# A change to a kernel

A Trainium2 kernel in Tile. Each change is traced through the code before it is run; then its result is given, and at the end why.

## The inputs

From the reference program:

~~~python
D_MODEL = 2048
BATCH = 1
SEQ = 512
DEPTH = 2
N_MIXERS = 2
ROPE_THETA = 500000.0
NORM_EPS = 1e-6
BLOCK = 128
POS_OFFSET_MAX = 1024
NEG_INF = -1e30
MLA_HEADS = 16
MLA_Q_RANK = 512
MLA_KV_RANK = 512
MLA_NOPE = 128
MLA_ROPE = 64
MLA_V = 128
MLA_WIDTH = MLA_HEADS * MLA_V
MLA_IN = MLA_Q_RANK + MLA_KV_RANK + MLA_ROPE + MLA_WIDTH
SWA_Q_HEADS = 32
SWA_KV_HEADS = 4
SWA_GROUP = SWA_Q_HEADS // SWA_KV_HEADS
SWA_HEAD_DIM = 64
SWA_WINDOW = 128
SWA_ROPE_DIM = SWA_HEAD_DIM // 4
SWA_WIDTH = SWA_Q_HEADS * SWA_HEAD_DIM
SWA_KV_WIDTH = SWA_KV_HEADS * SWA_HEAD_DIM
SWA_IN = SWA_WIDTH + 2 * SWA_KV_WIDTH + SWA_WIDTH
N_MLA = (DEPTH + 1) // 2
N_SWA = DEPTH // 2
DEPTH_2 = 1
CHUNK = 64
D_MIX = D_MODEL
SB_WIDTH = D_MIX // 2
LRU_WIDTH = D_MIX - SB_WIDTH
SB_HEAD_DIM = 128
SB_HEADS = SB_WIDTH // SB_HEAD_DIM
LRU_BLOCKS = 8
LRU_BLOCK_DIM = LRU_WIDTH // LRU_BLOCKS
CONV_WIDTH = 4
LRU_C = 8.0
Q_BLOCK = 128
EPS = 1e-6
D_IN = 4 * SB_WIDTH + 2 * LRU_WIDTH
def setup_inputs(seed=0):
    out = dict(first_inputs(seed))
    for name, value in second_inputs(seed + 1).items():
        if name != "x":
            out[name + "_2"] = value
    return out
def setup_inputs(seed=0):
    import zlib
    import numpy as np
    out = dict(_drawn_inputs(seed))
    spreads = {}
    factors = {'layer_norm': 3.785,
     'mla_q_norm': 8.0,
     'mla_kv_norm': 7.579,
     'swa_sinks': 6.419,
     'norm_gain_2': 5.326,
     'q_norm_gain_2': 8.0,
     'k_norm_gain_2': 8.0,
     'conv_b_2': 9.647,
     'lru_b_a_2': 64.0,
     'lru_b_x_2': 64.0}
    for name, (base, spread) in spreads.items():
        noise = np.random.default_rng([zlib.crc32(name.encode()), seed]).standard_normal(out[name].shape)
        drawn = base * np.exp(spread * noise) if base else spread * noise
        out[name] = __import__('jax').numpy.asarray(drawn.astype(out[name].dtype))
    for name, factor in factors.items():
        out[name] = (out[name] * factor).astype(out[name].dtype)
    return out
~~~

## The kernel

This version passes the check below. Parts that the changes do not touch are left out, as marked.

~~~python
import math
import numpy as np
import concourse.bass as bass
import concourse.tile as tile
from concourse import mybir
F32 = mybir.dt.float32
F32R = mybir.dt.float32r
BF16 = mybir.dt.bfloat16
I32 = mybir.dt.int32
AF = mybir.ActivationFunctionType
ALU = mybir.AluOpType
AX = mybir.AxisListType
PSUM = bass.MemoryType.PSUM
DRAM = bass.MemoryType.DRAM
P = 128
S = 512
D = 2048
KT = D // P
NB = S // P
EPS = 1e-6
NEG = -1e30
THETA = 500000.0
V_G1, V_G2, V_GF, V_G3 = 0, 16, 32, 48
V_QN, V_KVN = 64, 68
V_QG, V_KG = 72, 73
V_CW, V_CB, V_BA, V_BX, V_LAM = 74, 106, 114, 122, 130
V_SINK = 138
NV = 170
C_ID, C_MASK, C_TRI, C_F1, C_F2 = 0, 128, 384, 512, 513
NC = 514
N_CHUNK = {"1": 110, "2": 104, "3": 130}
def r(start, n):
    return list(range(start, start + n))
def mla_rope_cols(g):
    a = [192 * (4 * g + h) + 128 + d for h in range(4) for d in range(32)]
    b = [c + 32 for c in a]
    return a, b
def swa_group_cols(base, heads, n0):
    hs = [n0 + h for h in range(heads)]
    cols = [base + 64 * h + d for h in hs for d in range(8)]
    cols += [base + 64 * h + 8 + d for h in hs for d in range(8)]
    cols += [base + 64 * h + 16 + d for h in hs for d in range(48)]
    return cols
class Prog:
    def __init__(self, tc, io):
        self.tc = tc
        self.nc = tc.nc
        self.io = io
        self.specs = {"1": [], "2": [], "3": []}
    def chunk(self, layer, blocks):
        nc = self.nc
        spec = self.specs[layer]
        raw = self.wraw.tile([P, 1024], F32, tag="raw", name="wraw")
        nc.sync.dma_start(out=raw, in_=self.io["w" + layer][len(spec)])
        spec.append(blocks)
        parts = []
        for s in range(2):
            sl = slice(512 * s, 512 * s + 512)
            hi = self.whi.tile([P, 512], F32R, tag="hi", name="whi")
            lo = self.wlo.tile([P, 512], F32R, tag="lo", name="wlo")
            nc.scalar.copy(hi, raw[:, sl])
            nc.vector.tensor_sub(lo, raw[:, sl], hi.bitcast(F32))
            parts.append((hi, lo))
        def sub(i, n=P):
            c = i * n
            hi, lo = parts[c // 512]
            c %= 512
            return hi[:, c:c + n], lo[:, c:c + n]
        return sub
    def mm3(self, ps, w, x, start, stop):
        nc = self.nc
        nc.tensor.matmul(ps, w[0], x[0], start=start, stop=False)
        nc.tensor.matmul(ps, w[0], x[1], start=False, stop=False)
        nc.tensor.matmul(ps, w[1], x[0], start=False, stop=stop)
    def mm3s(self, ps, x, w, start, stop, **kw):
        nc = self.nc
        first = nc.tensor.matmul(ps, x[0], w[0], start=start, stop=False, **kw)
        nc.tensor.matmul(ps, x[0], w[1], start=False, stop=False, **kw)
        nc.tensor.matmul(ps, x[1], w[0], start=False, stop=stop, **kw)
        return first
    def proj(self, layer, src, cols, x, ps, order=range(KT)):
        n = len(x)
        for c in range(n // 8):
            sub = self.chunk(layer, [(src, order[8 * c + k], cols) for k in range(8)])
            for k in range(8):
                kk = 8 * c + k
                self.mm3(ps, sub(k), x[kk], kk == 0, kk == n - 1)
    def group_chunk(self, layer, src, colss, order, c):
        n = 8 // len(colss)
        return self.chunk(layer, [(src, order[n * c + k], cols) for k in range(n) for cols in colss])
    def group(self, layer, src, colss, x, pss, order=range(KT), pre=()):
        nm = len(colss)
        n = 8 // nm
        for c in range(KT // n):
            sub = pre[c] if c < len(pre) else self.group_chunk(layer, src, colss, order, c)
            for k in range(n):
                kk = n * c + k
                for m in range(nm):
                    self.mm3(pss[m], sub(nm * k + m), x[kk], kk == 0, kk == KT - 1)
    def split(self, pool, src, tag, name, shape=(P, S), eng=None):
        nc = self.nc
        h = pool.tile(list(shape), F32R, tag=tag + "h", name=name + "_h")
        l = pool.tile(list(shape), F32R, tag=tag + "l", name=name + "_l")
        nc.scalar.copy(h, src)
        (eng or nc.vector).tensor_sub(l, src, h.bitcast(F32))
        return h, l
    def rsqrt(self, pool, m, out):
        nc = self.nc
        y0 = pool.tile([P, S], F32, tag="rs0", name="rs0")
        t = pool.tile([P, S], F32, tag="rs1", name="rs1")
        self.act(y0, m, AF.Ln)
        self.act(y0, y0, AF.Exp, scale=-0.5)
        nc.vector.tensor_mul(t, y0, y0)
        nc.vector.tensor_mul(t, t, m)
        nc.vector.tensor_scalar(t, t, -0.5, 1.5, op0=ALU.mult, op1=ALU.add)
        nc.vector.tensor_mul(out, y0, t)
    def colsum(self, ps, sq):
        h = self.ep.tile([P, S], F32R, tag="rs0", name="csh")
        l = self.ep.tile([P, S], F32R, tag="rs1", name="csl")
        self.nc.scalar.copy(h, sq)
        self.nc.vector.tensor_sub(l, sq, h.bitcast(F32))
        self.nc.tensor.matmul(ps, self.ones, h, start=True, stop=False)
        self.nc.tensor.matmul(ps, self.ones, l, start=False, stop=True)
    def build(self, stop=99):
        self.first = None
        tc, nc, io = self.tc, self.nc, self.io
        def pool(name, bufs=1, side="left", space=None):
            kw = {} if space is None else {"space": space}
            p = tc.alloc_tile_pool(name=name, bufs=bufs, side=side, reuse_waits="tile", **kw)
            return p
# ... lines 131 to 136 left out
        vec = self.vec = cp.tile([P, NV], F32, name="vec")
        cst = self.cst = cp.tile([P, NC], F32, name="cst")
# ... lines 139 to 142 left out
        self.ones = cp.tile([P, P], F32R, name="ones")
        one = ep.tile([P, P], F32, tag="sq", name="one")
        nc.gpsimd.memset(one, 1.0)
        nc.vector.tensor_copy(self.ones, one)
        self.identb = cp.tile([P, P], BF16, name="identb")
        self.maskb = cp.tile([P, 2 * P], BF16, name="maskb")
        nc.vector.tensor_copy(self.identb, self.ident)
        nc.vector.tensor_copy(self.maskb, cst[:, C_MASK:C_MASK + 2 * P])
        self.x2d = dr.tile([KT, P, S], F32, name="x2d")
        self.ylru = dr.tile([8, P, S], F32, name="ylru")
        self.x3d = dr.tile([KT, P, S], F32, name="x3d")
# ... lines 154 to 162 left out
    def trig(self, pool, freq):
        nc, ep = self.nc, self.ep
        cos = pool.tile([P, S], F32, name="cos")
        sin = pool.tile([P, S], F32, name="sin")
        posi = ep.tile([P, S], I32, tag="sg", name="posi", bufs=2)
        nc.sync.dma_start(out=posi, in_=self.io["pos"])
        ang = ep.tile([P, S], F32, tag="rs0", name="ang")
        nc.vector.tensor_copy(ang, posi)
        nc.vector.tensor_scalar(ang, ang, freq, None, op0=ALU.mult)
        n = ep.tile([P, S], F32, tag="rs1", name="tn")
        magic = 1.5 * 2.0 ** 23
        nc.vector.tensor_scalar(n, ang, 1.0 / (2.0 * math.pi), magic, op0=ALU.mult, op1=ALU.add)
        nc.vector.tensor_scalar(n, n, -magic, None, op0=ALU.add)
        c1 = 6.28125
        c2 = float(np.float32(math.floor((2.0 * math.pi - c1) * 2.0 ** 20) / 2.0 ** 20))
        c3 = float(np.float32(2.0 * math.pi - c1 - c2))
        for c in (c1, c2, c3):
            nc.vector.scalar_tensor_tensor(ang, n, -c, ang, op0=ALU.mult, op1=ALU.add)
        lim = float(np.float32(3.1415925))
        nc.vector.tensor_scalar(ang, ang, lim, -lim, op0=ALU.min, op1=ALU.max)
        nc.scalar.activation(sin, ang, AF.Sin)
        nc.scalar.activation(ang, ang, AF.Abs)
        nc.scalar.activation(cos, ang, AF.Sin, scale=-1.0, bias=self.halfpi)
        return cos, sin
    def behind(self, later, first):
        nosync = mybir.DependencyInfo(mybir.DependencyClass.NoSync, mybir.DependencyReason.DATA)
        self.tc.add_manual_dep(later.ins, first.ins.name, nosync, reason="table set order")
    def table_set(self, last):
        pre = self.nc.scalar.preload_act_table_set("natural_log_exp_and_others")
        for x in last:
            self.behind(pre, x)
        return pre
    def act(self, *args, **kw):
        i = self.nc.scalar.activation(*args, **kw)
        if self.first is not None:
            self.behind(i, self.first)
        return i
    def gate(self, yp, m, ps, scale_row, y=None, sig=False):
        nc = self.nc
        if y is None:
            y = yp.tile([P, S], F32, tag=f"y{m}", name=f"y{m}")
        sg = self.ep.tile([P, S], F32, tag="sg", name="sg", bufs=2)
        nc.vector.tensor_mul(y, ps, scale_row)
        act = self.act(sg, y, AF.Sigmoid)
        nc.gpsimd.tensor_mul(y, y, sg)
        return (y, act) if sig else y
    def layer1(self, pool, stop):
        tc, nc, io = self.tc, self.nc, self.io
        vec, cst, cp, ep = self.vec, self.cst, self.cp, self.ep
        self.halfpi = cp.tile([P, 1], F32, name="halfpi")
# ... lines 213 to 218 left out
        ps = tc.alloc_tile_pool(name="ps1", bufs=2, space=PSUM, reuse_waits="tile")
        xg, pre = [], []
        acc = rows.tile([P, S], F32, tag="acc", name="acc1")
        ckv_cols = [r(512 + P * m, P) for m in range(4)]
        for k in range(KT):
            xt = ep.tile([P, S], F32, tag="xt", name="xt", bufs=2)
# ... lines 225 to 229 left out
        cos, sin = self.trig(cpool, cst[:, C_F1:C_F1 + 1])
        def psj():
            return ps.tile([P, S], F32, tag="pj", name="pj", bufs=3)
        def pss():
            return ps.tile([P, S], F32, tag="s", name="s", bufs=2)
        W = "mla_w_in"
        rstd1 = rows.tile([P, S], F32, tag="rstd", name="rstd1")
        m1 = early.tile([P, S], F32, tag="m1", name="m1")
        cn = {}
        for nm, base, gcol in (("kv", 512, V_KVN), ("q", 0, V_QN)):
# ... lines 240 to 243 left out
            cacc = early.tile([P, S], F32, tag="cacc", name="cacc" + nm)
            for m in range(4):
# ... lines 246 to 250 left out
                cr = early.tile([P, S], F32, tag=f"cr{m}", name=f"cr{nm}{m}")
# ... lines 252 to 262 left out
            mc = early.tile([P, S], F32, tag="mc", name="mc")
            nc.vector.scalar_tensor_tensor(mc, sb, 1.0 / 512, m1, op0=ALU.mult, op1=ALU.add)
            sc = early.tile([P, S], F32, tag="sc", name="sc")
# ... lines 266 to 273 left out
        kr = ep.tile([P, S], F32, tag="sg", name="kr", bufs=2)
        nc.vector.tensor_mul(kr, b, rstd1)
        krt = ep.tile([P, S], F32, tag="rs0", name="krt")
# ... lines 277 to 280 left out
        krk = cpool.tile([P, S], F32R, name="krk")
        krl = cpool.tile([64, S], F32R, name="krl")
# ... lines 283 to 285 left out
        Y = []
# ... lines 287 to 292 left out
        tp = pool("l1t", 2)
        qk = {}
        V = {}
        QR = {}
        def do_v(g):
# ... lines 298 to 300 left out
            for t in range(NB):
# ... lines 302 to 306 left out
                h = tp.tile([P, S], F32R, tag="vh", name="vh", bufs=6)
                l = tp.tile([P, S], F32R, tag="vl", name="vl", bufs=6)
# ... lines 309 to 311 left out
        def do_qr(g):
# ... lines 313 to 320 left out
            for i, (ba, bb, op) in enumerate(((b1, b2, ALU.subtract), (b2, b1, ALU.add))):
                t1 = ep.tile([P, S], F32, tag="rs0", name="t1")
                t2 = ep.tile([P, S], F32, tag="rs1", name="t2")
# ... lines 324 to 327 left out
            for h in range(4):
                q = tp.tile([P, S], F32R, tag="QR", name="QR", bufs=6)
# ... lines 330 to 334 left out
        def do_qk(h):
            sub = self.chunk("1", [("mla_w_uq", k, r(192 * h, P)) for k in range(4)] + [("mla_w_ukv", k, r(256 * h, P)) for k in range(4)])
            out = []
            for i, nm in enumerate(("q", "kv")):
# ... lines 339 to 341 left out
                hi = tp.tile([P, S], F32R, tag=f"qk{i}h", name=f"qk{i}h", bufs=3)
                lo = tp.tile([P, S], F32R, tag=f"qk{i}l", name=f"qk{i}l", bufs=3)
                nc.scalar.copy(hi, b)
                nc.vector.tensor_sub(lo, b, hi.bitcast(F32))
                out.append((hi, lo))
            qk[h] = out
        scale = 192.0 ** -0.5
        def scores(h):
            q, k = qk.pop(h)
            qr = QR.pop(h)
            ps_ = []
            for i in range(NB):
                n = P * (i + 1)
                qs = slice(P * i, n)
                sb = pss()
                so = sb[:, 0:n]
                nc.tensor.matmul(so, q[0][:, qs], k[0][:, 0:n], start=True, stop=False)
                nc.tensor.matmul(so, q[0][:, qs], k[1][:, 0:n], start=False, stop=False)
                nc.tensor.matmul(so, q[1][:, qs], k[0][:, 0:n], start=False, stop=False)
                nc.tensor.matmul(so, qr[:, qs], krk[:, 0:n], start=False, stop=False)
                nc.tensor.matmul(so, qr[0:64, qs], krl[:, 0:n], start=False, stop=False)
                nc.tensor.matmul(sb[:, qs], self.identb, self.maskb[:, P:2 * P], start=False, stop=True)
                st = ep.tile([P, 4], F32, tag="st", name="st", bufs=8)
                nc.vector.tensor_reduce(st[:, 0:1], so, axis=AX.X, op=ALU.max)
                nc.vector.tensor_scalar(st[:, 1:2], st[:, 0:1], -scale, None, op0=ALU.mult)
                pt = tp.tile([P, n], F32, tag=f"p{i}", name=f"p{i}")
                nc.scalar.activation(pt, so, AF.Exp, bias=st[:, 1:2], scale=scale, accum_out=st[:, 2:3])
                nc.vector.reciprocal(st[:, 3:4], st[:, 2:3])
                nc.vector.tensor_scalar(pt, pt, st[:, 3:4], None, op0=ALU.mult)
                ps_.append(pt)
            return ps_
        def values(h, ps_):
            o = ps.tile([P, S], F32, tag="o", name="o", bufs=1)
            for j in range(NB):
                n = P * (NB - j)
                tb = ps.tile([P, S], F32, tag="t", name="t", bufs=2)
                for i in range(j, NB):
                    nc.tensor.transpose(tb[:, P * (i - j):P * (i - j) + P], ps_[i][:, P * j:P * j + P], self.ident)
                ph = tp.tile([P, S], F32R, tag="pth", name="pth")
                pl = tp.tile([P, S], F32R, tag="ptl", name="ptl")
                nc.scalar.copy(ph[:, 0:n], tb[:, 0:n])
                nc.vector.tensor_sub(pl[:, 0:n], tb[:, 0:n], ph[:, 0:n].bitcast(F32))
                vh, vl = V[h // 4][j]
                hc = slice(P * (h % 4), P * (h % 4) + P)
                self.mm3(o[:, P * j:S], (vh[:, hc], vl[:, hc]), (ph[:, 0:n], pl[:, 0:n]), j == 0, j == NB - 1)
            nc.vector.tensor_mul(Y[h], o, Y[h])
# ... lines 388 to 393 left out
        for h in range(16):
            nxt = scores(h + 1) if h + 1 < 16 else None
            values(h, ps_)
            ps_ = nxt
            if h % 4 == 0 and h < 12:
                do_qr(h // 4 + 1)
            if h % 4 == 1 and h < 12:
                do_v(h // 4 + 1)
            if h + 3 < 16:
# ... lines 403 to 405 left out
        ysp = pool("l1y", 1, side="right")
        ys = [self.split(ysp, Y[h], f"ys{h}", f"ys{h}") for h in range(16)]
        yp.release()
        xgp = self.xgp = pool("l2x", 1)
        acc = rows.tile([P, S], F32, tag="acc", name="acc2")
        xg = []
        def evac(m, b):
            xr = ep.tile([P, S], F32, tag="xt", name="xr", bufs=2)
            nc.sync.dma_start(out=xr, in_=io["xt"][m])
            nc.vector.tensor_add(xr, xr, b)
            nc.sync.dma_start(out=self.x2d[m], in_=xr)
            xg.append(self.xsplit(xgp, m, xr, vec[:, V_G2 + m:V_G2 + m + 1]))
            self.sqsum(acc, m, xr)
        self.outproj("1", "mla_w_out", ys, psj, [psj(), psj()], evac)
        ysp.release()
        ps.release()
        self.xg2, self.acc2 = xg, acc
    def rope16(self, f, half, cos, sin):
        nc, ep = self.nc, self.ep
        t = ep.tile([P, S], F32, tag="rs0", name="rt")
        u = ep.tile([P, S], F32, tag="rs1", name="ru")
        h2 = 2 * half
        nc.vector.tensor_mul(t[0:h2], f[0:h2], cos[0:h2])
        nc.vector.tensor_mul(u[0:half], f[half:h2], sin[half:h2])
        nc.vector.tensor_mul(u[half:h2], f[0:half], sin[0:half])
        nc.vector.tensor_sub(f[0:half], t[0:half], u[0:half])
        nc.vector.tensor_add(f[half:h2], t[half:h2], u[half:h2])
    def rcols(self, ps, pool, row, name):
        nc = self.nc
        for t in range(NB):
            nc.tensor.transpose(ps[:, P * t:P * t + P], row[:, P * t:P * t + P], self.ident)
        col = pool.tile([P, NB], F32, name=name)
        nc.vector.tensor_copy(col, ps.rearrange("p (t c) -> p t c", t=NB)[:, :, 0])
        return col
    def head_rows(self, heads, h):
        out = []
        for d0, c0, n in ((0, 8 * h, 8), (8, 8 * heads + 8 * h, 8), (16, 16 * heads + 48 * h, 48)):
            while n:
                m = min(n, P - c0 % P)
                out.append((d0, c0 // P, c0 % P, m))
                d0, c0, n = d0 + m, c0 + m, n - m
        return out
    def layer2(self, pool, stop):
        tc, nc, io = self.tc, self.nc, self.io
        vec, cst, cp, ep, rows = self.vec, self.cst, self.cp, self.ep, self.rows
        xg = self.xg2
        W = "swa_w_in"
        yp = pool("l2yp", 1, side="right")
        tp = pool("l2t", 1, side="right")
        ps = tc.alloc_tile_pool(name="ps2", bufs=2, space=PSUM, reuse_waits="tile")
        def psj():
            return ps.tile([P, S], F32, tag="pj", name="pj", bufs=2)
        def pss():
            return ps.tile([P, S], F32, tag="s", name="s", bufs=2)
        banks = [psj(), psj(), pss(), pss()]
        self.group("2", W, [r(2560 + P * m, P) for m in range(4)], xg, banks)
        Y = []
        for m in range(4):
            Y.append(yp.tile([P, S], F32, tag=f"y{m}", name=f"y{m}"))
            nc.scalar.copy(Y[m], banks[m])
        rstd = rows.tile([P, S], F32, tag="rstd", name="rstd2")
        m2 = ep.tile([P, S], F32, tag="sq", name="m2")
# ... lines 468 to 470 left out
        self.rsqrt(ep, m2, rstd)
        cos, sin = self.trig(tp, cst[:, C_F2:C_F2 + 1])
        nsink = tp.tile([P, 32], F32, name="nsink")
        nc.vector.tensor_scalar(nsink, vec[:, V_SINK:V_SINK + 32], -1.0, None, op0=ALU.mult)
        def evac(b, rope):
            f = ep.tile([P, S], F32, tag="sg", name="qf", bufs=2)
            nc.vector.tensor_mul(f, b, rstd)
            if rope:
                self.rope16(f, rope, cos, sin)
            return self.split(tp, f, "qs", "qs")
        def gather(out, p0, src, heads, h, only):
            for d0, t, r0, n in self.head_rows(heads, h):
                if t == only:
                    nc.gpsimd.dma_start(out=out[p0 + d0:p0 + d0 + n].bitcast(F32), in_=src[r0:r0 + n].bitcast(F32))
        kcols = swa_group_cols(2048, 4, 0)
        KK = [tp.tile([P, S], F32R, name=f"kk{g}") for g in range(4)]
        KL = [tp.tile([P, S], F32R, name=f"kl{g}") for g in range(2)]
        for t in range(2):
            b = psj()
            self.proj("2", W, kcols[P * t:P * t + P], xg, b)
            hi, lo = evac(b, 32 if t == 0 else 0)
            for g in range(4):
                gather(KK[g], 0, hi, 4, g, t)
                gather(KK[g], 64, hi, 4, g, t)
                gather(KL[g // 2], 64 * (g % 2), lo, 4, g, t)
        for m in range(4):
            self.gate(yp, m, Y[m], rstd, Y[m])
        rcol = self.rcols(pss(), tp, rstd, "rcol2")
        banks = [psj(), psj(), pss(), pss()]
        for c in range(4):
            sub = self.chunk("2", [(W, 4 * c + k, r(2304, 256)) for k in range(4)])
            for k in range(4):
                kk = 4 * c + k
                for t in range(NB):
                    x = (xg[kk][0][:, P * t:P * t + P], xg[kk][1][:, P * t:P * t + P])
                    self.mm3s(banks[t][:, 0:256], x, sub(k, 256), kk == 0, kk == KT - 1)
        V = []
        for t in range(NB):
            h = tp.tile([P, 256], F32R, name=f"v2h{t}")
            l = tp.tile([P, 256], F32R, name=f"v2l{t}")
            nc.scalar.activation(h, banks[t][:, 0:256], AF.Copy, scale=rcol[:, t:t + 1])
            nc.vector.scalar_tensor_tensor(l, banks[t][:, 0:256], rcol[:, t:t + 1], h.bitcast(F32), op0=ALU.mult, op1=ALU.subtract)
            V.append((h, l))
        for m in range(4, 12):
            b = psj()
            self.proj("2", W, r(2560 + P * m, P), xg, b)
            Y.append(self.gate(yp, m, b, rstd))
        for m in range(12, KT):
            Y.append(yp.tile([P, S], F32, tag=f"y{m}", name=f"y{m}"))
        def late_gate(m):
            b = psj()
            self.proj("2", W, r(2560 + P * m, P), xg, b)
            gx = ep.tile([P, S], F32, tag="rs0", name="gx")
            sg = ep.tile([P, S], F32, tag="rs1", name="sgl")
            nc.vector.tensor_mul(gx, b, rstd)
            nc.scalar.activation(sg, gx, AF.Sigmoid)
            nc.gpsimd.tensor_mul(gx, gx, sg)
            return gx
        QS = {}
        def do_q(g, t):
            for h in range(8):
                if any(x[1] == t for x in self.head_rows(8, h)) and 8 * g + h not in QS:
                    QS[8 * g + h] = tp.tile([P, S], F32R, tag="QS", name="QS", bufs=10)
            qcols = swa_group_cols(0, 8, 8 * g)
            b = psj()
            self.proj("2", W, qcols[P * t:P * t + P], xg, b)
            hi, lo = evac(b, 64 if t == 0 else 0)
            hr = 64 * (g % 2)
            for h in range(8):
                if 8 * g + h in QS:
                    gather(QS[8 * g + h], hr, hi, 8, h, t)
                    gather(QS[8 * g + h], 64 - hr, lo, 8, h, t)
        gx = {}
        def attn(m):
            g = m // 4
            hr = 64 * (g % 2)
            kk, kl = KK[g], KL[g // 2]
            sink = vec[:, V_SINK + 2 * m:V_SINK + 2 * m + 2]
            pr = {}
            o = [None, None]
            def scores(i):
                q = (QS[2 * m], QS[2 * m + 1])
                w = P if i == 0 else 2 * P
                qs = slice(P * i, P * i + P)
                ks = slice(P * (i + 1) - w, P * (i + 1))
                sb = pss()
                s3 = sb[:, 0:2 * w].rearrange("p (a w) -> p a w", a=2)
                for a in range(2):
                    so = sb[:, a * w:a * w + w]
                    nc.tensor.matmul(so, q[a][:, qs], kk[:, ks], start=a == 0, stop=False, skip_group_check=True)
                    nc.tensor.matmul(so, q[a][hr:hr + 64, qs], kl[hr:hr + 64, ks], start=False, stop=False, skip_group_check=True)
                nc.tensor.matmul(s3, self.identb, self.maskb[:, None, 2 * P - w:2 * P].to_broadcast([P, 2, w]), start=False, stop=True, skip_group_check=True)
                st = ep.tile([P, 10], F32, tag="st", name="st", bufs=8)
                mx, nm, l, es, rl = (st[:, 2 * c:2 * c + 2] for c in range(5))
                nc.vector.tensor_reduce(mx, s3, axis=AX.X, op=ALU.max)
                nc.vector.scalar_tensor_tensor(nm, mx, -0.125, nsink[:, 2 * m:2 * m + 2], op0=ALU.mult, op1=ALU.min)
                nc.vector.tensor_add(es, sink, nm)
                nc.scalar.activation(es, es, AF.Exp)
                p = tp.tile([P, 2, w], F32, tag="p", name="p", bufs=4)
                for a in range(2):
                    nc.scalar.activation(p[:, a], s3[:, a], AF.Exp, scale=0.125, bias=nm[:, a:a + 1], accum_out=l[:, a:a + 1])
                nc.vector.tensor_add(l, l, es)
                nc.vector.reciprocal(rl, l)
                for a in range(2):
                    nc.vector.tensor_scalar(p[:, a], p[:, a], rl[:, a:a + 1], None, op0=ALU.mult)
                pr[i] = p
            def values(j):
                tb = ps.tile([P, S], F32, tag="t", name="t", bufs=2)
                w = pr[j].shape[2]
                for a in range(2):
                    nc.tensor.transpose(tb[:, P * a:P * a + P], pr[j][:, a, w - P:w], self.ident)
                    if j < NB - 1:
                        nc.tensor.transpose(tb[:, 256 + P * a:256 + P * a + P], pr[j + 1][:, a, 0:P], self.ident)
                n = 512 if j < NB - 1 else 256
                ph = tp.tile([P, S], F32R, tag="pth", name="pth", bufs=2)
                pl = tp.tile([P, S], F32R, tag="ptl", name="ptl", bufs=2)
                nc.scalar.copy(ph[:, 0:n], tb[:, 0:n])
                nc.vector.tensor_sub(pl[:, 0:n], tb[:, 0:n], ph[:, 0:n].bitcast(F32))
                vh, vl = V[j]
                c = slice(64 * g, 64 * g + 64)
                parts = {0: [(0, 0, 0, 512, True)], 1: [(0, 256, 0, 256, False), (1, 0, 256, 256, True)],
                         2: [(1, 0, 0, 512, False)], 3: [(1, 256, 0, 256, False)]}[j]
                for bank, c0, s0, n, start in parts:
                    if o[bank] is None:
                        o[bank] = ps.tile([P, S], F32, tag="o", name="o", bufs=2)
                    oo = o[bank][0:64, c0:c0 + n]
                    for i, (vv, pp) in enumerate(((vh, ph), (vh, pl), (vl, ph))):
                        nc.tensor.matmul(oo, vv[:, c], pp[:, s0:s0 + n], start=start and i == 0, stop=i == 2, skip_group_check=True)
            def finish(bank):
                if m >= 12 and bank == 0:
                    gx[m] = late_gate(m)
                for a in range(2):
                    y = Y[m][64 * a:64 * a + 64, 256 * bank:256 * bank + 256].rearrange("p (b c) -> p b c", b=2)
                    oo = o[bank][0:64].rearrange("p (b a c) -> p b a c", b=2, a=2)[:, :, a]
                    if m < 12:
                        nc.vector.tensor_mul(y, oo, y)
                    else:
                        g3 = gx[m][64 * a:64 * a + 64, 256 * bank:256 * bank + 256].rearrange("p (b c) -> p b c", b=2)
                        nc.vector.tensor_mul(y, oo, g3)
            def step(j):
                values(j)
                if j % 2:
                    finish(j // 2)
            return [lambda i=i: scores(i) for i in range(NB)], [lambda j=j: step(j) for j in range(NB)]
        order = (1, 2, 3, 0)
        for t in order:
            do_q(0, t)
        items = [attn(m) for m in range(KT)]
        sc = [f for it in items for f in it[0]]
        va = [f for it in items for f in it[1]]
        done = 0
        for n in range(4 * KT):
            while done < min(4 * KT, n + 3):
                sc[done]()
                done += 1
            va[n]()
            if n % 4 == 1 and n // 16 < 3:
                do_q(n // 16 + 1, order[n // 4 % 4])
        self.xgp.release()
        ysp = pool("l2y", 1)
        ys = [self.split(ysp, Y[h], f"ys{h}", f"ys{h}") for h in range(16)]
        tp.release()
        yp.release()
        rows3 = self.rows3 = pool("rows3", 1, side="right")
        xgp = self.xgp = pool("l3x", 1, side="right")
        gg = rows3.tile([P, KT], F32, name="gg")
        nc.vector.tensor_mul(gg, vec[:, V_GF:V_GF + KT], vec[:, V_G3:V_G3 + KT])
        acc = rows.tile([P, S], F32, tag="acc", name="acc3")
        accf = rows3.tile([P, S], F32, tag="accf", name="accf")
        xg = []
        def evac2(m, b):
            xr = ep.tile([P, S], F32, tag="xt", name="xr", bufs=2)
            nc.sync.dma_start(out=xr, in_=self.x2d[m])
            nc.vector.tensor_add(xr, xr, b)
            nc.sync.dma_start(out=self.x3d[m], in_=xr)
            xg.append(self.xsplit(xgp, m, xr, gg[:, m:m + 1]))
            self.sqsum(acc, m, xr)
            self.sqsum(accf, m, xr, vec[:, V_GF + m:V_GF + m + 1])
        self.outproj("2", "swa_w_out", ys, psj, [psj(), psj()], evac2)
        ysp.release()
        ps.release()
        self.xg3, self.acc3, self.accf = xg, acc, accf
    def layer3(self, pool, stop):
        tc, nc, io = self.tc, self.nc, self.io
        vec, cst, cp, ep, rows3 = self.vec, self.cst, self.cp, self.ep, self.rows3
        xg = self.xg3
        W = "w_in_2"
        yp = pool("l3yp", 1)
        lp = pool("l3l", 1)
        ps = tc.alloc_tile_pool(name="ps3", bufs=2, space=PSUM, reuse_waits="tile")
        def psj():
            return ps.tile([P, S], F32, tag="pj", name="pj", bufs=2)
        def pss():
            return ps.tile([P, S], F32, tag="s", name="s", bufs=4)
        Y = [None] * KT
        xr4 = [lp.tile([P, S + 3], F32, tag="xl", name="xl", bufs=4) for m in range(4)]
        banks = [psj(), psj(), pss(), pss()]
        self.group("3", W, [r(4096 + P * m, P) for m in range(4)], xg, banks)
        for m in range(4):
            nc.scalar.copy(xr4[m][:, 3:S + 3], banks[m])
        rstdf = rows3.tile([P, S], F32, tag="rstdf", name="rstdf")
        rstd = rows3.tile([P, S], F32, tag="rstd", name="rstd3")
        mt = rows3.tile([P, S], F32, tag="mt", name="mt")
        mf = ep.tile([P, S], F32, tag="sq", name="mf")
# ... lines 675 to 686 left out
        c4 = rows3.tile([P, 8], F32, name="c4")
        lt = rows3.tile([P, 8], F32, name="lt")
# ... lines 689 to 697 left out
        def lru_a(g, xl, b):
            nc.gpsimd.memset(xl[:, 0:3], 0.0)
            nc.vector.tensor_mul(xl[:, 3:S + 3], b, rstd)
            xc = lp.tile([P, S], F32, tag="xc", name="xc", bufs=2)
            cw = [vec[:, V_CW + 8 * i + g:V_CW + 8 * i + g + 1] for i in range(4)]
            nc.vector.tensor_scalar(xc, xl[:, 3:S + 3], cw[3], vec[:, V_CB + g:V_CB + g + 1], op0=ALU.mult, op1=ALU.add)
            for i in range(3):
                nc.vector.scalar_tensor_tensor(xc, xl[:, i:i + S], cw[i], xc, op0=ALU.mult, op1=ALU.add)
            return xc, self.split(lp, xc, "xcs", "xcs")
        def lru_g(g, xc, xs):
            if g % 4 == 0:
# ... lines 709 to 713 left out
            u = lp.tile([P, S], F32, name=f"lu{g}")
            v = lp.tile([P, S], F32, name=f"lv{g}")
# ... lines 716 to 720 left out
        def lru_r(g):
            y0 = lp.tile([P, S], F32, name=f"lr{g}")
            nc.gpsimd.tensor_scalar(y0, U[g], 1e-18, None, op0=ALU.max)
            self.act(y0, y0, AF.Ln)
            last.append(self.act(y0, y0, AF.Exp, scale=-0.5))
            R0[g] = y0
        def lru_b(g):
            u, v, y0 = U[g], VV[g], R0[g]
            t = lp.tile([P, S], F32, tag="lt", name="lt", bufs=2)
            rec = lp.tile([P, S], F32, tag="lrec", name="lrec", bufs=2)
# ... lines 731 to 742 left out
        def gate_pre(m, col):
            b = psj()
            self.proj("3", W, r(col, P), xg, b)
            return b
        def sb_gate(m):
            b = psj()
            self.proj("3", W, r(3072 + P * m, P), xg, b)
            Y[m], sig = self.gate(yp, m, b, rstd, sig=True)
            last.append(sig)
        def lru_gate(m):
            b = psj()
            self.proj("3", W, r(5120 + P * m, P), xg, b)
            gx = ep.tile([P, S], F32, tag="xt", name="gx", bufs=2)
            sg = ep.tile([P, S], F32, tag="sg", name="sg", bufs=2)
            nc.vector.tensor_mul(gx, b, rstd)
            last.append(self.act(sg, gx, AF.Sigmoid))
            nc.gpsimd.tensor_mul(gx, gx, sg)
            nc.gpsimd.tensor_mul(Y[8 + m], Y[8 + m], gx)
            nc.gpsimd.dma_start(out=self.ylru[m], in_=Y[8 + m])
        xs, bs = {}, {}
        for g in range(8):
# ... lines 764 to 767 left out
            else:
                xl = lp.tile([P, S + 3], F32, tag="xl", name="xl", bufs=4)
# ... lines 770 to 785 left out
        tp = pool("l3t", 1)
        tri = tp.tile([P, P], F32R, name="tri")
        nones = tp.tile([P, P], F32R, name="nones")
        nc.vector.tensor_copy(tri, cst[:, C_TRI:C_TRI + P])
        nc.vector.tensor_scalar(nones, self.ones.bitcast(F32), -1.0, None, op0=ALU.mult)
        qg = rows3.tile([P, 1], F32, name="qg")
# ... lines 792 to 794 left out
        def do_v(g):
# ... lines 796 to 810 left out
            for t in range(NB):
                h = tp.tile([P, 256], F32R, tag="vh", name="vh", bufs=8)
                l = tp.tile([P, 256], F32R, tag="vl", name="vl", bufs=8)
# ... lines 814 to 816 left out
        def do_qk(h):
            out = []
            for i in range(2):
                b = psj()
                self.proj("3", W, r(1024 * i + P * h, P), xg, b)
                raw = ep.tile([P, S], F32, tag="xt", name="raw", bufs=2)
                sq = ep.tile([P, S], F32, tag="sq", name="sqh")
                nc.scalar.copy(raw, b)
                nc.vector.tensor_mul(sq, raw, raw)
                sb = ps.tile([P, S], F32, tag="c", name="c", bufs=1)
                self.colsum(sb, sq)
                ms = ep.tile([P, S], F32, tag="sq", name="ms")
                nc.vector.scalar_tensor_tensor(ms, sb, 1.0 / P, mt, op0=ALU.mult, op1=ALU.add)
                sc = ep.tile([P, S], F32, tag="sg", name="sch", bufs=2)
                self.rsqrt(ep, ms, sc)
                nc.vector.scalar_tensor_tensor(raw, raw, gains[i], sc, op0=ALU.mult, op1=ALU.mult)
                hi = tp.tile([P, S], F32R, tag=f"qk{i}h", name="qkh", bufs=3)
                lo = tp.tile([P, S], F32R, tag=f"qk{i}l", name="qkl", bufs=3)
# ... lines 835 to 839 left out
        Z, SP, O = {}, {}, {}
        def sb_scores(h, j):
# ... lines 842 to 850 left out
            t = tp.tile([P, n], F32, tag="spt", name="spt", bufs=2)
# ... lines 852 to 855 left out
            sh = tp.tile([P, n], F32R, tag=f"sph{j}", name="sph", bufs=2 if j else 1)
            sl = tp.tile([P, n], F32R, tag=f"spl{j}", name="spl", bufs=2 if j else 1)
# ... lines 858 to 860 left out
        def sb_values(h, j):
# ... lines 862 to 869 left out
            w = tp.tile([P, n], F32, tag="spw", name="spw", bufs=1)
            self.act(w, zb, AF.Exp)
            wh = tp.tile([P, n], F32R, tag="wh", name="wh", bufs=2)
            wl = tp.tile([P, n], F32R, tag="wl", name="wl", bufs=2)
            nc.scalar.copy(wh, w)
            nc.vector.tensor_sub(wl, w, wh.bitcast(F32))
            if j == NB - 1:
                O[h] = ps.tile([P, S], F32, tag="o", name="o", bufs=1)
# ... lines 878 to 900 left out
        order = [0, 8, 1, 9, 2, 10, 3, 11, 4, 12, 13, 14, 15, 5, 6, 7]
        ys = {}
        for h in order:
            y = Y[h]
            if h >= 8:
                y = ep.tile([P, S], F32, tag="xt", name="yl", bufs=2)
                nc.sync.dma_start(out=y, in_=self.ylru[h - 8])
            ys[h] = self.split(ysp, y, f"ys{h}", f"ys{h}", eng=nc.gpsimd if h >= 8 else None)
        tp.release()
        yp.release()
        def evac(m, b):
            xr = ep.tile([P, S], F32, tag="xt", name="xr", bufs=2)
            nc.sync.dma_start(out=xr, in_=self.x3d[m])
            nc.vector.scalar_tensor_tensor(xr, xr, vec[:, V_GF + m:V_GF + m + 1], rstdf, op0=ALU.mult, op1=ALU.mult)
            nc.vector.tensor_add(xr, xr, b)
            nc.sync.dma_start(out=io["out"][m], in_=xr)
        self.outproj("3", "w_out_2", [ys[h] for h in order], psj, [psj(), psj(), pss(), pss()], evac, order)
        ysp.release()
        rows3.release()
        ps.release()
    def xsplit(self, pool, k, x, g):
        nc = self.nc
        h = pool.tile([P, S], F32R, tag=f"xh{k}", name=f"xh{k}")
        l = pool.tile([P, S], F32R, tag=f"xl{k}", name=f"xl{k}")
        nc.scalar.activation(h, x, AF.Copy, scale=g)
        nc.vector.scalar_tensor_tensor(l, x, g, h.bitcast(F32), op0=ALU.mult, op1=ALU.subtract)
        return h, l
    def sqsum(self, acc, k, x, g=None):
        nc = self.nc
        kw = {} if g is None else {"scale": g}
        if k == 0:
            nc.scalar.activation(acc, x, AF.Square, **kw)
        else:
            sq = self.ep.tile([P, S], F32, tag="sq", name="sq")
            nc.scalar.activation(sq, x, AF.Square, **kw)
            nc.gpsimd.tensor_add(acc, acc, sq)
    def outproj(self, layer, src, ys, psj, banks, evac, order=range(KT)):
        nb = len(banks)
        self.group(layer, src, [r(P * m, P) for m in range(nb)], ys, banks, order)
        for m in range(nb):
            evac(m, banks[m])
        for m in range(nb, KT):
            b = psj()
            self.proj(layer, src, r(P * m, P), ys, b, order)
            evac(m, b)
def host_arrays(specs, inputs):
    src = {k: np.asarray(inputs[k])[0] for k in ("mla_w_in", "mla_w_uq", "mla_w_ukv", "mla_w_out", "swa_w_in", "swa_w_out", "w_in_2", "w_out_2")}
    for k in ("lru_w_a_2", "lru_w_x_2"):
        src[k] = np.asarray(inputs[k])[0].reshape(1024, P)
    out = {}
    for layer, spec in specs.items():
        w = np.zeros((N_CHUNK[layer], P, 1024), np.float32)
        for i, blocks in enumerate(spec):
            c0 = 0
            for name, k, cols in blocks:
                n = len(cols)
                a = src[name][P * k:P * k + P]
                if cols[-1] - cols[0] == n - 1 and cols == list(range(cols[0], cols[0] + n)):
                    w[i, :, c0:c0 + n] = a[:, cols[0]:cols[0] + n]
                else:
                    w[i, :, c0:c0 + n] = a[:, cols]
                c0 += n
        out["w" + layer] = w
    g = lambda a: np.asarray(a, np.float32).reshape(-1, P).T
    vec = np.zeros((P, NV), np.float32)
    ln = np.asarray(inputs["layer_norm"])
    vec[:, V_G1:V_G1 + 16] = g(ln[0])
    vec[:, V_G2:V_G2 + 16] = g(ln[1])
# ... lines 969 to 978 left out
    vec[:, V_LAM:V_LAM + 8] = g(inputs["lru_lambda_2"])
    vec[:, V_SINK:V_SINK + 32] = np.asarray(inputs["swa_sinks"]).reshape(1, 32)
    out["vec"] = vec
    cst = np.zeros((P, NC), np.float32)
    i = np.arange(P)
    cst[:, C_ID:C_ID + P] = np.eye(P)
    cst[:, C_MASK:C_MASK + P] = np.where(i[None, :] <= i[:, None], NEG, 0.0)
    cst[:, C_MASK + P:C_MASK + 2 * P] = np.where(i[None, :] > i[:, None], NEG, 0.0)
    cst[:, C_TRI:C_TRI + P] = np.where(i[None, :] <= i[:, None], -1.0, 0.0)
    f64 = np.float32(THETA) ** (-np.arange(0, 64, 2, dtype=np.float32) / np.float32(64))
    f16 = np.float32(THETA) ** (-np.arange(0, 16, 2, dtype=np.float32) / np.float32(16))
    cst[:, C_F1] = f64[i % 32]
    cst[:, C_F2] = f16[i % 8]
    out["cst"] = cst
    out["pos"] = np.ascontiguousarray(np.broadcast_to(np.asarray(inputs["positions"]).reshape(1, S), (P, S)))
    out["xt"] = np.ascontiguousarray(np.asarray(inputs["x"])[0].T).reshape(KT, P, S)
    return out
IN_SHAPES = {
    "xt": (KT, P, S), "pos": (P, S), "vec": (P, NV), "cst": (P, NC),
    "w1": (N_CHUNK["1"], P, 1024), "w2": (N_CHUNK["2"], P, 1024), "w3": (N_CHUNK["3"], P, 1024),
}
def kernel(**inputs):
    import concourse.bacc as _bacc
    from concourse.bass_utils import run_bass_kernel_spmd as _run
    nc = _bacc.Bacc("TRN2", target_bir_lowering=False, num_devices=1)
    io = {k: nc.dram_tensor(f"in_{k}_dram", s, I32 if k == "pos" else F32, kind="ExternalInput").ap() for k, s in IN_SHAPES.items()}
    io["out"] = nc.dram_tensor("out_0_dram", (KT, P, S), F32, kind="ExternalOutput").ap()
    with tile.TileContext(nc, schedule_with_timeline_sim=True) as tc:
        prog = Prog(tc, io)
        prog.build()
    arrays = {f"in_{k}_dram": v for k, v in host_arrays(prog.specs, inputs).items()}
    res = _run(nc, [arrays], core_ids=[0])
    out = res.results[0]["out_0_dram"]
    return np.ascontiguousarray(out.reshape(D, S).T).reshape(1, S, D)
~~~

## The check

Each version is built for the chip and then run in the instruction-level simulator with its race detector on. The run must end, and the outputs must be finite and agree with the reference within bounds. A version can fail by a data race, a semaphore race, a deadlock, NaN or inf, wrong values, a read of memory that it has not written, or a refusal by the build. The simulator fills memory that was never written with NaN and refuses most reads of bytes that still belong to an earlier tile. Tile gives a tile its slot at its first write; tiles of one tag take their slots in the order in which the code first writes them, while other ready work may be reordered; a deadlock over slots is found when the kernel is built.

## Change 1, to the kernel above

~~~diff
--- before.py
+++ after.py
@@ -35,12 +35,9 @@
     a = [192 * (4 * g + h) + 128 + d for h in range(4) for d in range(32)]
     b = [c + 32 for c in a]
     return a, b
-def swa_group_cols(base, heads, n0):
-    hs = [n0 + h for h in range(heads)]
-    cols = [base + 64 * h + d for h in hs for d in range(8)]
-    cols += [base + 64 * h + 8 + d for h in hs for d in range(8)]
-    cols += [base + 64 * h + 16 + d for h in hs for d in range(48)]
-    return cols
+def swa_pair_cols(base):
+    head = r(0, 8) + r(16, 24) + r(8, 8) + r(40, 24)
+    return [base + 64 * h + d for h in range(2) for d in head]
 class Prog:
     def __init__(self, tc, io):
         self.tc = tc
@@ -420,16 +417,15 @@
         ysp.release()
         ps.release()
         self.xg2, self.acc2 = xg, acc
-    def rope16(self, f, half, cos, sin):
+    def rope_pair(self, f, cos, sin):
         nc, ep = self.nc, self.ep
         t = ep.tile([P, S], F32, tag="rs0", name="rt")
         u = ep.tile([P, S], F32, tag="rs1", name="ru")
-        h2 = 2 * half
-        nc.vector.tensor_mul(t[0:h2], f[0:h2], cos[0:h2])
-        nc.vector.tensor_mul(u[0:half], f[half:h2], sin[half:h2])
-        nc.vector.tensor_mul(u[half:h2], f[0:half], sin[0:half])
-        nc.vector.tensor_sub(f[0:half], t[0:half], u[0:half])
-        nc.vector.tensor_add(f[half:h2], t[half:h2], u[half:h2])
+        nc.gpsimd.tensor_mul(t, f, cos)
+        for p in range(0, P, 32):
+            q = p ^ 32
+            nc.gpsimd.tensor_mul(u[p:p + 32], f[q:q + 32], sin[q:q + 32])
+        nc.gpsimd.tensor_add(f, t, u)
     def rcols(self, ps, pool, row, name):
         nc = self.nc
         for t in range(NB):
@@ -437,14 +433,6 @@
         col = pool.tile([P, NB], F32, name=name)
         nc.vector.tensor_copy(col, ps.rearrange("p (t c) -> p t c", t=NB)[:, :, 0])
         return col
-    def head_rows(self, heads, h):
-        out = []
-        for d0, c0, n in ((0, 8 * h, 8), (8, 8 * heads + 8 * h, 8), (16, 16 * heads + 48 * h, 48)):
-            while n:
-                m = min(n, P - c0 % P)
-                out.append((d0, c0 // P, c0 % P, m))
-                d0, c0, n = d0 + m, c0 + m, n - m
-        return out
     def layer2(self, pool, stop):
         tc, nc, io = self.tc, self.nc, self.io
         vec, cst, cp, ep, rows = self.vec, self.cst, self.cp, self.ep, self.rows
@@ -472,27 +460,24 @@
         cos, sin = self.trig(tp, cst[:, C_F2:C_F2 + 1])
         nsink = tp.tile([P, 32], F32, name="nsink")
         nc.vector.tensor_scalar(nsink, vec[:, V_SINK:V_SINK + 32], -1.0, None, op0=ALU.mult)
-        def evac(b, rope):
+        def pair(cols):
+            b = psj()
+            self.proj("2", W, cols, xg, b)
             f = ep.tile([P, S], F32, tag="sg", name="qf", bufs=2)
             nc.vector.tensor_mul(f, b, rstd)
-            if rope:
-                self.rope16(f, rope, cos, sin)
-            return self.split(tp, f, "qs", "qs")
-        def gather(out, p0, src, heads, h, only):
-            for d0, t, r0, n in self.head_rows(heads, h):
-                if t == only:
-                    nc.gpsimd.dma_start(out=out[p0 + d0:p0 + d0 + n].bitcast(F32), in_=src[r0:r0 + n].bitcast(F32))
-        kcols = swa_group_cols(2048, 4, 0)
+            self.rope_pair(f, cos, sin)
+            return f
         KK = [tp.tile([P, S], F32R, name=f"kk{g}") for g in range(4)]
-        KL = [tp.tile([P, S], F32R, name=f"kl{g}") for g in range(2)]
+        KL = [tp.tile([P, S], F32R, name=f"kl{g}") for g in range(4)]
         for t in range(2):
-            b = psj()
-            self.proj("2", W, kcols[P * t:P * t + P], xg, b)
-            hi, lo = evac(b, 32 if t == 0 else 0)
-            for g in range(4):
-                gather(KK[g], 0, hi, 4, g, t)
-                gather(KK[g], 64, hi, 4, g, t)
-                gather(KL[g // 2], 64 * (g % 2), lo, 4, g, t)
+            f = pair(swa_pair_cols(2048 + P * t))
+            for a in range(2):
+                kk, kl = KK[2 * t + a], KL[2 * t + a]
+                fa = f[64 * a:64 * a + 64]
+                for half in range(2):
+                    nc.scalar.copy(kk[64 * half:64 * half + 64], fa)
+                for half in range(2):
+                    nc.vector.tensor_sub(kl[64 * half:64 * half + 64], fa, kk[64 * a:64 * a + 64].bitcast(F32))
         for m in range(4):
             self.gate(yp, m, Y[m], rstd, Y[m])
         rcol = self.rcols(pss(), tp, rstd, "rcol2")
@@ -527,29 +512,25 @@
             nc.gpsimd.tensor_mul(gx, gx, sg)
             return gx
         QS = {}
-        def do_q(g, t):
-            for h in range(8):
-                if any(x[1] == t for x in self.head_rows(8, h)) and 8 * g + h not in QS:
-                    QS[8 * g + h] = tp.tile([P, S], F32R, tag="QS", name="QS", bufs=10)
-            qcols = swa_group_cols(0, 8, 8 * g)
-            b = psj()
-            self.proj("2", W, qcols[P * t:P * t + P], xg, b)
-            hi, lo = evac(b, 64 if t == 0 else 0)
-            hr = 64 * (g % 2)
-            for h in range(8):
-                if 8 * g + h in QS:
-                    gather(QS[8 * g + h], hr, hi, 8, h, t)
-                    gather(QS[8 * g + h], 64 - hr, lo, 8, h, t)
+        def do_q(m):
+            f = pair(swa_pair_cols(P * m))
+            QS[m] = []
+            for a in range(2):
+                q = tp.tile([P, S], F32R, tag="QS", name="QS", bufs=8)
+                own = slice(64 * a, 64 * a + 64)
+                oth = slice(64 - 64 * a, 128 - 64 * a)
+                nc.scalar.copy(q[own], f[own])
+                nc.vector.tensor_sub(q[oth], f[own], q[own].bitcast(F32))
+                QS[m].append(q)
         gx = {}
         def attn(m):
             g = m // 4
-            hr = 64 * (g % 2)
-            kk, kl = KK[g], KL[g // 2]
+            kk, kl = KK[g], KL[g]
             sink = vec[:, V_SINK + 2 * m:V_SINK + 2 * m + 2]
             pr = {}
             o = [None, None]
             def scores(i):
-                q = (QS[2 * m], QS[2 * m + 1])
+                q = QS[m]
                 w = P if i == 0 else 2 * P
                 qs = slice(P * i, P * i + P)
                 ks = slice(P * (i + 1) - w, P * (i + 1))
@@ -558,7 +539,7 @@
                 for a in range(2):
                     so = sb[:, a * w:a * w + w]
                     nc.tensor.matmul(so, q[a][:, qs], kk[:, ks], start=a == 0, stop=False, skip_group_check=True)
-                    nc.tensor.matmul(so, q[a][hr:hr + 64, qs], kl[hr:hr + 64, ks], start=False, stop=False, skip_group_check=True)
+                    nc.tensor.matmul(so, q[a][:, qs], kl[:, ks], start=False, stop=False, skip_group_check=True)
                 nc.tensor.matmul(s3, self.identb, self.maskb[:, None, 2 * P - w:2 * P].to_broadcast([P, 2, w]), start=False, stop=True, skip_group_check=True)
                 st = ep.tile([P, 10], F32, tag="st", name="st", bufs=8)
                 mx, nm, l, es, rl = (st[:, 2 * c:2 * c + 2] for c in range(5))
@@ -612,9 +593,8 @@
                 if j % 2:
                     finish(j // 2)
             return [lambda i=i: scores(i) for i in range(NB)], [lambda j=j: step(j) for j in range(NB)]
-        order = (1, 2, 3, 0)
-        for t in order:
-            do_q(0, t)
+        for m in range(3):
+            do_q(m)
         items = [attn(m) for m in range(KT)]
         sc = [f for it in items for f in it[0]]
         va = [f for it in items for f in it[1]]
@@ -624,8 +604,8 @@
                 sc[done]()
                 done += 1
             va[n]()
-            if n % 4 == 1 and n // 16 < 3:
-                do_q(n // 16 + 1, order[n // 4 % 4])
+            if n % 4 == 1 and n // 4 + 3 < KT:
+                do_q(n // 4 + 3)
         self.xgp.release()
         ysp = pool("l2y", 1)
         ys = [self.split(ysp, Y[h], f"ys{h}", f"ys{h}") for h in range(16)]
@@ -988,7 +968,8 @@
     f64 = np.float32(THETA) ** (-np.arange(0, 64, 2, dtype=np.float32) / np.float32(64))
     f16 = np.float32(THETA) ** (-np.arange(0, 16, 2, dtype=np.float32) / np.float32(16))
     cst[:, C_F1] = f64[i % 32]
-    cst[:, C_F2] = f16[i % 8]
+    j = i % 64
+    cst[:, C_F2] = np.where(j < 8, f16[i % 8], np.where((j >= 32) & (j < 40), -f16[i % 8], 0))
     out["cst"] = cst
     out["pos"] = np.ascontiguousarray(np.broadcast_to(np.asarray(inputs["positions"]).reshape(1, S), (P, S)))
     out["xt"] = np.ascontiguousarray(np.asarray(inputs["x"])[0].T).reshape(KT, P, S)
~~~

### Trace

1. Hunks, in order.
   - `swa_group_cols` becomes `swa_pair_cols`: 128 columns for two heads.
   - `rope16` becomes `rope_pair`: full-tile GpSimd work, tags `rs0` and `rs1`.
   - `head_rows` goes.
   - `evac` and `gather` become `pair`. KL grows from 2 to 4 tiles, and KK/KL are filled by engine copies instead of DMAs.
   - `do_q(m)` makes two QS tiles per pair, bufs 10 to 8.
   - `attn` takes `kl = KL[g]`, `q = QS[m]`, and the second matmul uses all 128 rows.
   - The prologue is three `do_q`; the loop calls `do_q(n // 4 + 3)`.
   - C_F2 becomes signed and partly zero.

2. Columns. `head = r(0, 8) + r(16, 24) + r(8, 8) + r(40, 24)`, and `r(start, n)` takes a count. Positions 0-7 hold d 0-7, 8-31 hold d 16-39, 32-39 hold d 8-15, 40-63 hold d 40-63. That is 64 distinct values, and 128 for two heads. In `host_arrays` the printed test sees `cols[-1] - cols[0]` = 127 = n-1, which alone would take the contiguous branch. The added `cols == list(range(...))` is false, so `a[:, cols]` is used and the permutation survives. K and Q share the permutation, so dot products are unchanged.

3. Chunk count against `N_CHUNK["2"]` = 104. First group 8, K 2x2 = 4, V 4, gates 4..15 12x2 = 24, Q 16x2 = 32, output group 4, output rest 14x2 = 28. The sum is 104.

4. Rotation values. With j = i % 64: frequency f for j<8, -f for 32..39, otherwise 0. In `trig`, angle 0 gives sin 0, and cos is Sin(halfpi), about 1. Negative angles reduce by the same magic rounding, `AF.Abs` makes cosine even, and the clamp is symmetric. For p=0, q=32: `u[0:32] = f[32:64] * sin[32:64]` is -x2·sin on rows 0-7 and 0 on rows 8-31. For p=32, q=0: +x1·sin on rows 32-39. For p=64, q=96 and for p=96, q=64: the same for the second head. `f = t + u` then gives x1·cos - x2·sin and x2·cos + x1·sin, while unrotated rows stay near f. All 128 rows of u are written by the four trips before the add.

5. Are those GpSimd operands legal? All are SBUF F32. `f[q:q+32]` and `sin[q:q+32]` start at the same partition; the output starts 32 away, on starts 0/32/64/96. The Trainium skill's GPSIMD page gives each core its native 16 partitions for ordinary work, and does not say whether an output quadrant may differ from the input quadrant. No printed rule refuses it; this remains a risk. That page also warns that successive Pool instructions do not form a barrier between cores. Here t, u and f are tile accesses, and Tile generates waits for them, so the final add's read of u is tracked.

6. K tiles. t=0,a=1: `fa` is f[64:128], KK[1] gets both halves by ScalarE copies. KL halves are `fa - kk[64:128]`, both inputs starting at partition 64, output at 0 or 64. The read half of kk was written by the copy with half = a. KK[2t+a] is KV head 2t+a from column base 2048+128t. For a=0 both inputs start at 0. Two SBUF inputs in different quadrants never occur here. All 128 rows of KK and KL are written.

7. Q tiles. a=0: hi in rows 0-63, lo in 64-127. a=1: reversed. `q[own]` and `f[own]` share their start; output `q[oth]` is disjoint from them. `q·kk` gives hi·khi + lo·khi; `q·kl` gives hi·klo + lo·klo. This covers the former three products and adds the small fourth. Operands stay F32R, written as F32R by engines, with the low part as the difference to the rounded value.

8. PSUM in `scores`. The first matmul with `start=a == 0` clears the bank's bits; a=1 goes to other columns of the same bank, whose bits are clear, so it overwrites and then accumulates. The mask closes it. Flags are unchanged. Banks: pj 2 + s 2 + t 2 + o 2 = 8.

9. QS rotation. The prologue writes pairs 0-2, six of eight slots. n=1 issues sc 3 and then do_q(3): eight slots. n=5: do_q(4) takes pair 0's slots; its last reader sc[3] came at n=1. A middle trip, n=29: do_q(10) replaces pair 6, whose sc[27] came at n=25. Last, n=49: do_q(15) replaces pair 11, whose sc[47] came at n=45. Pair 15's sc[60] comes at n=58, after do_q(15). `QS[m]` is looked up when scores runs, so no missing key arises.

10. Does the new timing cross `late_gate`? n=49 is `va[49]`, m=12, j=1: `finish(0)` makes gx(12) in tag `rs0`. Then do_q(15) runs `rope_pair`, whose t is also `rs0`. The last readers of gx(12) are the vector multiplies at n=51. The bufs default of `ep` is in the left-out part; one slot is the bad case. Previously no do_q ran after n=47, so this overlap is new.

11. Is it a cycle? t must wait for `finish(1)` of m=12, which comes later in code. That work needs values 50 and 51, scores up to 53 at most, tags `t`, `pth`, `ptl`, `p`, `st`, `s`, `o`, and QS[12], QS[13]. QS[13] was made at n=41. None of these tags is used by do_q(15), which holds at most `pj`, `sg`, `rs0`, `rs1`, QS and weight chunks. The pj bank is freed by `tensor_mul(f, b, rstd)`, before t. u may sit in `rs1`, which nothing wants before gate 13. Other ready work may be reordered past a blocked first write, so `finish(1)` proceeds, gx(12) is released, t gets its slot, and gx(13) at n=53 follows in tag order. There is a stall on GpSimd, and no cycle is visible.

12. Other holders. `sg` has two slots: f(15) holds one until its q copies, and late gates do not use that tag. Pair 15 is needed only at n=58, after the release at n=51.

13. Space. KL +2 tiles, QS -2 tiles, `qsh` and `qsl` gone (-2 tiles of 2 KiB): a net shrink of 4 KiB per partition in `l2t`.

14. Removed blocks. The gather DMAs go together with their waits, and the new writers are tracked engine writes. Printed code leaves no caller of `head_rows`, `rope16` or `swa_group_cols`. The left-out parts of layer 1, `build` and others cannot be checked.

15. Weighing. Layout, signs, chunk count, slots and space all close. The riskiest new access is t in `rs0` behind gx(12), closed by `finish(1)` needing nothing from do_q(15). Second is the GpSimd quadrant shift, where no rule was found either way. A pass is expected.

Verdict before the run: it passes the check (chance of passing: 80 in 100).

### Result

The version passed the check.

## Why change 1 passed

A near version failed with a data race:

~~~text
PsumBankConflict: PSUM bank conflict (core 0): PE WRITE(s_8167) and the earlier PE WRITE(s_8167) both use PSUM bank 2, partitions 0-31, and nothing orders them: the earlier instruction is PE instruction #4462 and engine PE is only synchronized with PE instructions through #4412. PSUM collision: two Tensor Engine matmuls from different row tiles (stationary operands at SBUF partitions 0 and 64, tiling mode 64x128) write the same PSUM bank quadrant (partitions 0-127 and 0-127) without ordering. The PE array runs different row tiles of one tiling mode concurrently; on trn2 this is NRT error 1004 (PSUM_COLLISION) at 4 or more fp32 columns per matmul and silently wrong sums at 1-2 columns.
[cut]
~~~

From that version to this one:

~~~diff
--- before.py
+++ after.py
@@ -540,5 +540,5 @@
                     so = sb[:, a * w:a * w + w]
                     nc.tensor.matmul(so, q[a][:, qs], kk[:, ks], start=a == 0, stop=False, skip_group_check=True)
-                    nc.tensor.matmul(so, q[a][64 * a:64 * a + 64, qs], kl[64 * a:64 * a + 64, ks], start=False, stop=False, skip_group_check=True)
+                    nc.tensor.matmul(so, q[a][:, qs], kl[:, ks], start=False, stop=False, skip_group_check=True)
                 nc.tensor.matmul(s3, self.identb, self.maskb[:, None, 2 * P - w:2 * P].to_broadcast([P, 2, w]), start=False, stop=True, skip_group_check=True)
                 st = ep.tile([P, 10], F32, tag="st", name="st", bufs=8)
~~~

The easiest place to break is the pair of low-part matmuls in `scores(i)`. Both halves a=0 and a=1 write the one bank of `sb`. Here each uses `q[a][:, qs]` with `kl[:, ks]`, so the stationary operand covers all 128 partitions and there is no 64-row tile to overlap another. It needs `kl` written on both halves, which `kl[64 * half:64 * half + 64]` does.

The near version sliced `64 * a:64 * a + 64`. Its stationary operands started at partition 0 for a=0 and 64 for a=1, both into `sb`. The message names exactly these: row tiles 0 and 64, mode 64x128, same tile `s_8167`, bank 2. It prints only #4462 of the pair, so the a=0 and a=1 low matmuls are the likely two. The full-height matmul between them did not count as ordering.

The rule, in the message and the Trainium skill's PSUM page: two TensorE writes from different row tiles of one tiling mode into one bank and quadrant must be ordered. Queue order is not enough. The kernel before the change had 64-row matmuls too, but `hr = 64 * (g % 2)` was the same for a=0 and a=1, so the 64-row matmuls into one `sb` tile all used one row tile. Chip behaviour of this version: not run.

The trace in hindsight. The forecast was right. Steps 2 to 4, 6, 7 and 9 to 13 carried it: columns, 104 chunks, signs, full writes of KK and KL, eight QS slots, the `rs0` overlap and space. The central risk was missed: step 7 states that `q·kl` spans both halves, and step 8 checks only flags and the count of eight banks. Neither asks which row tile each matmul uses. The pass settles for the simulator that the 32-partition shift on GpSimd in step 5 is accepted, and for the build that the `rs0` wait of steps 10 and 11 is no deadlock. On a chip the shift stays not run. Step 14 left the unprinted parts open.

To carry over. When matmuls take partition slices of their operands, list the start partition of each stationary operand that writes one PSUM bank and quadrant; different row tiles of one tiling mode there need real ordering, or else full-height operands, one common start partition or another bank, since TensorE queue order does not protect them.
